# A change to a kernel

A Trainium2 kernel in raw Bass. Each change is traced through the code before it is run; then its result is given, and at the end why.

## The inputs

From the reference program:

~~~python
D_MODEL = 1024
BATCH = 1
SEQ = 256
DEPTH = 4
DEC_BATCH = 8
DEC_SEQ = 4
PAST_LEN = 2048
PAGE_SIZE = 128
N_MIXERS = 3
LAYER_MIXER = tuple(i % N_MIXERS for i in range(DEPTH))
N_GDN = LAYER_MIXER.count(0)
N_MLA = LAYER_MIXER.count(1)
N_MLSTM = LAYER_MIXER.count(2)
GDN_HEADS = D_MODEL // 128
GDN_DK = 128
GDN_DV = 128
GDN_CONV = 4
GDN_CHUNK = 64
GDN_QKV = GDN_HEADS * (2 * GDN_DK + GDN_DV)
GDN_Z = GDN_HEADS * GDN_DV
MLA_HEADS = D_MODEL // 128
MLA_NOPE = 128
MLA_ROPE = 64
MLA_V = 128
MLA_Q_RANK = 3 * D_MODEL // 8
MLA_KV_RANK = D_MODEL // 4
MLA_SCALE = (MLA_NOPE + MLA_ROPE) ** -0.5
ROPE_THETA = 10000.0
Q_BLOCK = 128
ML_HEADS = 4
ML_DK = D_MODEL // (2 * ML_HEADS)
ML_DV = D_MODEL // ML_HEADS
ML_CHUNK = 64
ML_QK = ML_HEADS * ML_DK
ML_V = ML_HEADS * ML_DV
D_FF = ((8 * D_MODEL // 3 + 127) // 128) * 128
EPS = 1e-6
kernel_name = 'hybrid_gdn_mla_mlstm_macaron_step'
~~~

The reference program's inputs, by name, type and shape:

~~~text
x_prompt: float32 [1, 256, 1024]
x_sample: float32 [8, 4, 1024]
state_gdn_S: float32 [2, 8, 8, 128, 128]
state_gdn_conv: float32 [2, 8, 3, 3072]
cache_mla_latent: float32 [1, 160, 128, 256]
cache_mla_rope: float32 [1, 160, 128, 64]
state_mlstm_C: float32 [1, 8, 4, 128, 256]
state_mlstm_n: float32 [1, 8, 4, 128]
state_mlstm_m: float32 [1, 8, 4]
page_table: int32 [8, 16]
norm_gains: float32 [4, 6, 1024]
w_ffn_up: float32 [4, 2, 1024, 5632]
w_ffn_down: float32 [4, 2, 2816, 1024]
gdn_w_in: float32 [2, 1024, 4112]
gdn_conv_w: float32 [2, 4, 3072]
gdn_a_log: float32 [2, 8]
gdn_dt_bias: float32 [2, 8]
gdn_norm_w: float32 [2, 128]
gdn_w_out: float32 [2, 1024, 1024]
mla_w_in: float32 [1, 1024, 704]
mla_q_norm: float32 [1, 384]
mla_kv_norm: float32 [1, 256]
mla_w_uq: float32 [1, 384, 1536]
mla_w_ukv: float32 [1, 256, 2048]
mla_w_out: float32 [1, 1024, 1024]
mlstm_w_in: float32 [1, 1024, 3080]
mlstm_i_bias: float32 [1, 4]
mlstm_f_bias: float32 [1, 4]
mlstm_w_out: float32 [1, 1024, 1024]
~~~

## The kernel

This version passes the check below. Parts that the changes do not touch are left out, as marked.

~~~python
from contextlib import ExitStack
import numpy as np
import concourse.bass as bass
from concourse import mybir
F32 = mybir.dt.float32
F32R = mybir.dt.float32r
I32 = mybir.dt.int32
ALU = mybir.AluOpType
ACT = mybir.ActivationFunctionType
AX = mybir.AxisListType
P = 128
D = 1024
KC = D // P
SEQ = 256
NB, NT = 8, 4
NS = NB * NT
T = SEQ + NS
# ... lines 18 to 23 left out
CH = 64
HG = 8
MH = 8
LH = 4
# ... lines 28 to 35 left out
UNIT = 2048
NRAW = 4
NSPL = 2
def tables():
    def pack(items):
        cols, at, n = [], {}, 0
# ... lines 42 to 47 left out
        return np.concatenate(cols, axis=1), at
# ... lines 49 to 67 left out
    seqcol = (np.arange(NS)[:, None] // NT == np.arange(NB)[None, :]).astype(np.float32)
    pickcol = np.zeros((P, 23), np.float32)
    pickcol[:, 15] = 1.0
    gdn += [("pickcol", pickcol), ("seq", np.tile(seqcol, (4, 1))), ("keep", rows(~start_g)), ("eye", np.eye(HG, dtype=np.float32)),
            ("pick", np.eye(HG, dtype=np.float32).reshape(HG, 2, 4).transpose(0, 2, 1).reshape(HG, 8))]
# ... lines 73 to 79 stand in the diff
    ang = (inv[:, None] * pos[None, :]).astype(np.float32)
    causal = np.where(i <= j, 0.0, NEG).astype(np.float32)
    own = np.full((NS, NB, NS), NEG, np.float32)
    for b in range(NB):
# ... lines 84 to 91 left out
SIGNALS = {
# ... lines 93 to 109 left out
        a_ev_a=40, a_ev_d=40, a_sp=8, a_spt=8, a_own_p=1, a_ce=1, a_wkt=4, a_cqn=3, a_ckv=1, a_cq_split=3, a_dve_seq=36,
        a_kr=1, a_q_cos=4, a_q=4, a_k=4, a_qz=1, a_qr2=1, a_olt=1, a_olf=2, a_s_hi=1,
        a_tok=1, a_pm=8, a_max=8, a_pn=8, a_o_low=8, a_o_split=1, a_own_m=1, a_own_s=1, a_smax=8,
        a_sol=8, a_cd=1, a_c=1, a_cb=2, a_po=1, a_so=1,
# ... lines 114 to 125 stand in the diff
DOWN_K = (6, 6, 5, 5)
NGAIN = DEPTH * 6 * KC
NCONV = 2 * 4 * (GQKV // P)
V_GAIN, V_CONV, V_GN = 0, NGAIN, NGAIN + NCONV
# ... lines 130 to 171 left out
def trunk(nc, a, subs):
# ... lines 173 to 187 left out
    def sem(name):
        name = place[here[0]][name][0] if name in place.get(here[0], {}) else name
        if name not in sems:
            sems[name] = ctx.enter_context(nc.semaphore(name))
        return sems[name]
    def before(name):
        return place[here[0]][name][1] if name in place.get(here[0], {}) else 0
    def once(eng, name, v):
        eng.wait_ge(sem(name), v + before(name))
    with ctx:
# ... lines 198 to 200 left out
        w_hi = [sb(f"w_hi{s}", [P, UNIT], F32R) for s in range(NSPL)]
        w_lo = [sb(f"w_lo{s}", [P, UNIT], F32R) for s in range(NSPL)]
        x = sb("x", [P, KC, T])
        xn_at = nc.sbuf_base
        xn_hi = sb("xn_hi", [P, KC, T], F32R)
        xn_lo = sb("xn_lo", [P, KC, T], F32R)
        base = sb("base", [P, 2 * P + CH])
        ident, swapped, ones = base[:, 0:P], base[:, CH:CH + P], base[:, P + CH:2 * P + CH]
        vec = sb("vec", [P, V_ALL])
        eps_t = sb("eps_t", [P, 4])
        rr = sb("rr", [P, 2, T])
# ... lines 212 to 217 stand in the diff
        mix_words = (nc.sbuf_usable_end - free_at) // 4
        def at(name, shape, word, dt=F32):
            assert word + int(np.prod(shape[1:])) <= mix_words, (name, mix_words)
            return nc.alloc_sbuf_tensor_at(name, shape, dt, offset=free_at + 4 * word)
# ... lines 222 to 227 left out
        hi_ready, lo_ready, unit_used = sem("hi_ready"), sem("lo_ready"), sem("unit_used")
# ... lines 229 to 238 left out
        def slot(u, i=0):
            return (u + sum(e + 2 <= u + (0 if isinstance(i, int) else 4) for e in entries)) % NSPL
# ... lines 241 to 248 left out
        def wview(buf, u):
            _, k, n = units[u]
            return buf[:, 0:k * n].rearrange("p (k n) -> p k n", k=k)
        def xin(t):
            return (y, sq, fbuf)[t][:].rearrange(("p k t -> p (k t)", "p a b t -> p (a b t)")[t == 2])[:, 0:D]
        def spread(buf, u):
            _, k, n = units[u]
# ... lines 256 to 262 left out
        def sp_unit(sp, u):
            if u >= NRAW:
                sp.wait_ge(lo_ready, u - NRAW + 1)
            if u == 0:
                sp.dma_start(wview(raw[0], 0)[:, 0:H], units[0][0][:, 0:H]).then_inc(sem("first_in"), 16)
                sp.dma_start(wview(raw[0], 0)[:, H:KC], units[0][0][:, H:KC]).then_inc(raw_in[0], 16)
                return
            sp.dma_start(wview(raw[u % NRAW], u), units[u][0]).then_inc(raw_in[u % NRAW], 16)
        def act_split(act, u, i=0):
# ... lines 272 to 275 left out
            if last_use > 0:
                act.wait_ge(unit_used, 4 * i + last_use)
# ... lines 278 to 292 left out
        def pe_unit(pe, u, outs, hi, lo, start, stop, i=0, ready=None, late=0, leave=None, first=0, middle=None):
            _, nk, n = units[u]
            pe.wait_ge(lo_ready, 4 * i + u + 1)
            wh, wl = wview(w_hi[slot(u, i)], u), wview(w_lo[slot(u, i)], u)
            for m, out in enumerate(outs):
                if late and m == 1:
                    pe.wait_ge(ln_done, late)
                elif middle is not None and m == 1:
                    middle()
                c = slice(m * P, min((m + 1) * P, n))
                for k in (*range(first, nk), *range(first)):
                    if ready is not None and m == 0:
                        ready(k)
                    st, sp_ = start and k == first, stop and k == (first - 1) % nk
                    pe.matmul(out, wh[:, k, c], hi(k), start=st, stop=False)
                    pe.matmul(out, wh[:, k, c], lo(k), start=False, stop=False)
                    last = pe.matmul(out, wl[:, k, c], hi(k), start=False, stop=sp_)
                if leave is not None and m == 0:
                    last.then_inc(half_used, 1)
                    pe_leave_part(pe, leave)
            last.then_inc(unit_used, 1)
# ... lines 314 to 358 left out
        def pe_filled(pe, u, bank, count, cols=T):
# ... lines 360 to 451 left out
        def pe_lead(pe, n):
# ... lines 453 to 457 left out
            def term(g, m, bank, hi, lo, stop):
                wh, wl = entry_weights(n, g)
# ... lines 460 to 532 left out
        def xn(part):
            return lambda k: part[:, k, :]
        def entry_weights(n, g):
            u = ubase[n] + g
            hi, lo = (second_hi, second_lo) if g else (w_hi[slot(u)], w_lo[slot(u)])
# ... lines 538 to 553 left out
        def pe_enter_unit(pe, n, outs, last_half_low=None):
            weights = [tuple(entry_weights(n, g)) for g in range(2)]
            for k in range(led(n), KC):
# ... lines 557 to 561 left out
                for g, out, c in outs:
                    hi, lo = weights[g]
# ... lines 564 to 600 left out
        def pe_out(pe, n, u0, hi, lo, ready, first=0):
# ... lines 602 to 611 left out
        def sp_ffn(sp, n):
            _, l, f = subs[n]
# ... lines 614 to 626 left out
        def pe_ffn(pe, n):
# ... lines 628 to 634 left out
            def pair(j, i, jj):
# ... lines 636 to 667 left out
        def act_ffn(act, n):
            u0, f0 = ubase[n], nffn[n] * PAIRS
            def pair(j, i, first=False, second=False):
# ... lines 671 to 700 left out
        def dve_ffn(dve, n):
            u0, f0 = ubase[n], nffn[n] * PAIRS
            def pair(j, i, first=False, second=False):
# ... lines 704 to 762 left out
        SP, PE, ACTE, DVE, POOL = {"ffn": sp_ffn}, {"ffn": pe_ffn}, {"ffn": act_ffn}, {"ffn": dve_ffn}, {}
        token_tiles = [(slice(0, P), a["x_prompt"][0, 0:P, :], a["y_prompt"][0, 0:P, :]),
                       (slice(P, 2 * P), a["x_prompt"][0, P:2 * P, :], a["y_prompt"][0, P:2 * P, :]),
                       (slice(SEQ, T), a["x_sample"].rearrange("b t d -> (b t) d"),
                        a["y_sample"].rearrange("b t d -> (b t) d"))]
        table = {k: v for k, (_, v) in TAB.items()}
        w = [0]
        def carve(name, shape):
            t = at(name, shape, w[0])
            w[0] += -(-int(np.prod(shape[1:])) // 8) * 8
            return t
        KDB = sq[0:NS, 4:8, :].rearrange("p k t -> p (k t)")[:, 0:NB * P].rearrange("p (b e) -> p b e", b=NB)
        if any(q[0] == "gdn" for q in subs):
# ... lines 776 to 788 left out
            CE, COLS = carve("g_ce", [P, 4, 18]), rr[:, 1, :]
# ... lines 790 to 845 left out
        smp = lambda v: v[..., SEQ:T]
        tile = lambda p: slice(p * P, (p + 1) * P)
        chunk = lambda p, e: slice(p * P + e * CH, p * P + e * CH + CH)
        LNB, GG, GB, SP_, AB = 0, 1, 2, 4, 6
# ... lines 850 to 852 left out
        DBANK, KQBANK, ZBANK, XBANK, XTBANK = ((2, 3), (4, 5)), (6, 7), (2, 6), (4, 5), (7, 3)
        TBANK, UBANK, WBANK = (1, 1, 1, 1, 1, 1, 4, 5), ((2, 4), (3, 7)), ((5, 6), (0, 2))
        SUBANK, QSBANK, AYBANK, OBANK = (4, 5), (2, 6), (3, 7), (2, 2, 4, 6, 3, 7)
        halves = lambda e: slice(e * CH, (e + 1) * CH)
        quarter = lambda q: slice(q * NS, (q + 1) * NS)
# ... lines 858 to 925 left out
                                   gt("seq")[:, :, None].to_broadcast([P, NB, P]), ALU.mult).then_inc(sem("g_ym"), 1)
# ... lines 927 to 1317 left out
        def act_gdn(act, n):
            gi, u0 = subs[n][2], ubase[n]
            by_token = lambda v: v.rearrange("p k (b t) -> p k b t", b=NB)
            def first_tap(i):
# ... lines 1322 to 1331 left out
                for k in range(2):
                    last = act.activation(cacc[:, slot_, k, 0:CW - 3], cbuf[:, slot_, k, 0:CW - 3], ACT.Copy,
                                          scale=vec[:, r + k:r + k + 1])
# ... lines 1335 to 1364 left out
            def first_high(g):
# ... lines 1366 to 1368 left out
                hi, _ = split_first(n, g)
# ... lines 1370 to 1379 left out
            def v_scaled(t):
                g, p = t // 4, t // 2 % 2
                once(act, "g_t", t + 1)
                for hh in range(4):
                    c = 8 * p + 4 * g + hh
                    last = act.activation(Vb[:, g, p, hh, :], psum[:, TBANK[t], hh * P:(hh + 1) * P], ACT.Copy,
                                          scale=CE[:, 0, c:c + 1])
# ... lines 1387 to 1446 left out
            seq, cnt = sem("g_act_seq"), [1]
# ... lines 1448 to 1471 left out
            def q_scaled(p):
                for g in range(2):
                    once(act, "g_qs", 2 * p + g + 1)
                    for hh in range(4):
                        c = 8 * p + 4 * g + hh
                        rows = slice(0, P) if p else halves(1 - g)
                        last = act.activation(O[rows, g, p, hh, :], psum[rows, QSBANK[g], hh * P:(hh + 1) * P], ACT.Copy,
                                              scale=CE[rows, 3, c:c + 1])
# ... lines 1480 to 1488 left out
            def normed(p, g):
                for hh in range(4):
                    c = 8 * p + 4 * g + hh
                    last = act.activation(O[:, g, p, hh, :], O[:, g, p, hh, :], ACT.Copy, scale=RO[:, c:c + 1])
                last.then_inc(sem("g_on"), 1)
# ... lines 1494 to 1533 left out
        def act_gates(act, part):
            seq = sem("g_act_seq")
# ... lines 1536 to 1559 left out
        def dve_gdn(dve, n):
            gi, u0 = subs[n][2], ubase[n]
            seq, cnt = sem("g_dve_seq"), [0]
# ... lines 1563 to 1601 left out
            dve.tensor_copy(smask_r[:], gt("smask")).then_inc(sem("g_tabr"), 1)
# ... lines 1603 to 1618 left out
            both = y[0:HG, SP_:SP_ + 2, :]
# ... lines 1620 to 1634 left out
                                      gt("eye")[:, None, :].to_broadcast([HG, 12, HG]), ALU.mult).then_inc(sem("g_egx"), 1)
# ... lines 1636 to 1695 left out
            def first_low(g):
                once(dve, "g_x", g + 1)
                hi, lo = split_first(n, g)
# ... lines 1699 to 1764 left out
            def gated(k):
                p, g = (None, None, 0, 0, 1, 1)[k], k % 2
                once(dve, "g_ot", max(k, 1) + 1)
                src = psum[:, OBANK[k], o_cols(k)]
# ... lines 1769 to 1841 left out
        def gates(dve, step):
            once(dve, "g_lnp", 1)
            once(dve, "g_alog", 1)
            both = y[0:HG, SP_:SP_ + 2, :]
# ... lines 1846 to 1853 left out
            dve.tensor_copy(gsm[:, 8:16, None], g4[:, :, NT - 1:NT]).then_inc(sem("g_gl"), 1)
            dve.tensor_tensor(rows8(GB), rows8(GG), rows8(LNB), ALU.add).then_inc(sem("g_rows"), 1)
        def gate_ends(dve):
# ... lines 1857 to 1861 left out
            dve.tensor_tensor(smp(ends).rearrange("h (b t) -> h b t", b=NB),
                              g4[:, :, NT - 1:NT].to_broadcast([HG, NB, NT]), g4, ALU.subtract).then_inc(sem("g_rows"), 1)
# ... lines 1864 to 1872 left out
        if any(q[0] == "mlstm" for q in subs):
            w[0] = 0
            LC = 256
# ... lines 1876 to 1889 stand in the diff
            nall, nout = carve("l_nall", [P, LH + NB * LH]), carve("l_nout", [LH + NB * LH, P])
            DN, RD, RS = carve("l_dn", [P, 2, LH]), carve("l_rd", [P, 2, LH]), carve("l_rs", [P, 3])
            gb, m0, mnew = carve("l_gb", [LH, 2]), carve("l_m0", [LH, NB]), carve("l_mnew", [LH, 1 + NB])
# ... lines 1893 to 1899 stand in the diff
            LFT = [lf[:, 512 * k:512 * k + 512].rearrange("p (h i) -> p h i", h=4) for k in range(4)]
            LFS = [lf[:, 2048 + P * g:2048 + P * g + P].rearrange("p (h i) -> p h i", h=4) for g in range(2)]
        def lt(name):
            o, n_, r = table["c_mlstm"][name]
            return ltab[0:r, o:o + n_]
        rows4 = lambda r: y[0:LH, r, :]
        LM, LWI, LNM, LWJ, LI, LB, LA, LMT = range(8)
# ... lines 1907 to 1917 stand in the diff
                sp_unit(sp, u)
            once(sp, "unit_used", u0)
            sp.dma_start(ltab[:], a["c_mlstm"]).then_inc(sem("l_tab_in"), 16)
# ... lines 1921 to 1932 left out
            for p in range(2):
                once(sp, "l_c_new", 16 * p + 16)
                for h in (2 * p, 2 * p + 1):
                    sp.dma_start(a["ml_C_s"][g, :, h].rearrange("b d e -> d b e"), Cin[h][:, :, 0:LC]
                                 ).then_inc(sem(("l_c0_saved", "l_c_out0")[h > 0]), 16)
# ... lines 1938 to 1940 left out
            for h in range(LH):
                sp.dma_start(a["ml_C_p"][g, 0, h], Cp[:, h, 0:LC]).then_inc(sem("l_c_out1"), 16)
# ... lines 1943 to 1954 left out
        def pool_mlstm(pool, n):
            once(pool, "l_qw", 1)
            pool.memset(QM[:], 0.0).then_inc(sem("l_zero"), 1)
            once(pool, "l_zero", 1)
# ... lines 1959 to 1972 stand in the diff
            once(pe, "l_tab_in", 80)
            pe.transpose(psum[:, 6, 0:NB * LH], nrow[:], ident[0:NB * LH, 0:NB * LH]).then_inc(sem("l_n_turned"), 1)
            for i in range(1, 8):
# ... lines 1976 to 1999 stand in the diff
            for h in (0, 1):
                ml_products(pe, h)
            o_tile(pe, n, 1, ())
# ... lines 2003 to 2027 left out
            pe.wait_ge(lo_ready, u0 + 14)
            wh, wl = wview(w_hi[slot(u0 + 13)], u0 + 13), wview(w_lo[slot(u0 + 13)], u0 + 13)
# ... lines 2030 to 2041 left out
            last.then_inc(unit_used, 1)
            once(pe, "l_nall", 1)
            pe.transpose(psum[0:LH + NB * LH, 7, 0:P], nall[:], ident).then_inc(sem("l_n_turned"), 1)
            pe_out(pe, n, u0 + 13, xn(xn_hi), xn(xn_lo), None, first=1)
# ... lines 2046 to 2071 stand in the diff
            wh, wl = wview(w_hi[slot(u)], u), wview(w_lo[slot(u)], u)
            out, c, pairs = psum[:, t % 2, 0:T], tile(t % 2), list(pairs)
            for k in range(KC):
                pe.matmul(out, wh[:, k, c], xn_hi[:, k, :], start=k == 0, stop=False)
                pe.matmul(out, wh[:, k, c], xn_lo[:, k, :], start=False, stop=False)
                last = pe.matmul(out, wl[:, k, c], xn_hi[:, k, :], start=False, stop=k == KC - 1)
                if k == KC - 1:
                    last.then_inc(unit_used if t % 2 else sem("l_zt"), 1)
                if k in ((1, 4, 7), (2, 6), (1, 5))[max(t - 5, 0)] and pairs:
                    ml_update(pe, pairs.pop(0))
        def ml_samples(pe):
            once(pe, "l_n0", 1)
            once(pe, "l_tabr", 1)
            bank = psum[:, 6, :]
            pe.matmul(bank[:, 0:NS], identL[:], smaskL[:], start=True, stop=False)
            for h in range(LH):
# ... lines 2088 to 2116 stand in the diff
                pe.matmul(psum[quarter(h), 7, 0:LC + 1], WSs[quarter(h), :], lvs[quarter(h), :], start=True, stop=False)
            once(pe, "l_qm", 1)
            for h in range(LH):
                once(pe, f"l_c_in{h}", 16)
            for b in range(NB):
                for h in range(LH):
                    last = pe.matmul(psum[quarter(h), 7, 0:LC + 1], QM[:, h, b, :], Cin[h][:, b, :], start=False,
                                     stop=b == NB - 1)
# ... lines 2125 to 2138 stand in the diff
                once(pe, "l_w", 4)
                once(pe, "l_st", 4)
                once(pe, "l_ones", 1)
            else:
# ... lines 2143 to 2149 left out
            last.then_inc(sem("l_num"), 1)
        def ml_keys_turned(pe, p):
# ... lines 2152 to 2154 left out
            last.then_inc(sem("l_kt"), 1)
        def ml_state(pe, h):
# ... lines 2157 to 2159 left out
            last.then_inc(sem("l_cp"), 1)
        def ml_turned(pe, k):
# ... lines 2162 to 2167 left out
            else:
                once(pe, "l_hs", 1)
                once(pe, "l_f", 1)
                for e in range(2):
                    last = pe.transpose(psum[:, 4, tile(e)], Hs[:, tile(e)], ident)
            last.then_inc(sem("l_ot"), 1)
# ... lines 2174 to 2191 stand in the diff
                    act.wait_ge(seq, before("l_act_seq") + 1)
                    act.activation(tmp4(2), tmp4(1), ACT.Ln, bias=ones[0:LH, 0:1]).then_inc(sem("l_lnp"), 1)
                elif i == 2:
                    act_split(act, u0 + 5)
# ... lines 2196 to 2202 stand in the diff
                else:
                    act.wait_ge(unit_used, u0 + 10 + t // 2)
                act.activation(lo[:, t, :], psum[:, t % 2, 0:T], ACT.Copy).then_inc(sem("l_o"), 1)
            def o_sigmoid(j):
# ... lines 2207 to 2211 left out
                act.activation(v, v, ACT.Sigmoid).then_inc(sem("l_sg"), 1)
            def weights(h):
                once(act, "l_d", h + 1)
                src = psum[:, 2 + h % 2, :]
                act.activation(WST[:, h, 0:SEQ], src[:, 0:SEQ], ACT.Exp, bias=LCOL[:, h:h + 1])
                act.activation(WST[:, h, SEQ:384], src[:, SEQ:384], ACT.Exp, bias=LCOL[:, LH + h:LH + h + 1]
                               ).then_inc(sem("l_w"), 1)
            def normed(it):
                once(act, "l_r", it + 1)
                for h in range(LH):
                    act.activation(Hn[:, it, h, :], psum[:, NBANK[it][h], 0:LC], ACT.Copy, scale=RD[:, it, h:h + 1]
# ... lines 2223 to 2230 stand in the diff
            weights(2)
            weights(3)
            act_split(act, u0 + 11)
            act.preload_act_table_set("sigmoid_and_others")
            o_sigmoid(0)
            once(act, "l_r_s", 1)
            act.activation(Hs[:], psum[:, 7, 0:LC], ACT.Copy, scale=RS[:, 2:3]).then_inc(sem("l_hs"), 1)
# ... lines 2238 to 2246 left out
            for h in range(LH):
                once(act, "l_cp", h + 1)
                act.activation(Cp[:, h, :], psum[:, CBANK[h], 0:LC + 1], ACT.Copy).then_inc(sem("l_cpe"), 1)
            o_sigmoid(2)
            def high(k):
                it, g = l_item(k)
                once(act, "l_f", k + 1)
                src, cols = (LFS[g], slice(SEQ, T)) if it is None else (LFT[2 * it + g], tile(it))
                act.activation(xn_hi[:, 4 * g:4 * g + 4, cols], src, ACT.Copy).then_inc(sem("l_o_hi"), 1)
            act.wait_ge(unit_used, u0 + 13)
# ... lines 2257 to 2262 left out
            for i in range(H):
# ... lines 2264 to 2269 left out
                if i == 0:
                    act.preload_act_table_set("natural_log_exp_and_others")
                    once(act, "l_n_turned", 2)
                    act.activation(nout[:], psum[0:LH + NB * LH, 7, 0:P], ACT.Copy).then_inc(sem("l_n_out"), 1)
# ... lines 2274 to 2276 left out
        def dve_mlstm(dve, n):
            u0 = ubase[n]
            seq, cnt = sem("l_dve_seq"), [0]
            def step(ins):
                cnt[0] += 1
                ins.then_inc(seq, 1)
                dve.wait_ge(seq, before("l_dve_seq") + cnt[0])
            def kq_normed(i):
                dve.wait_ge(unit_used, u0 + i + 2)
                dst = lkq[:, (LH + 2 * i) % (2 * LH):(LH + 2 * i) % (2 * LH) + 2, :]
# ... lines 2287 to 2292 stand in the diff
                else:
                    dve.wait_ge(unit_used, u0 + 13)
                dve.tensor_tensor(lo[:, t, :], psum[:, t % 2, 0:T], rr[:, 0, :], ALU.mult).then_inc(sem("l_o_last"), 1)
            dve_split(dve, u0 + 2)
            dve.memset(lv[:, :, :, LC:LC + 1], 1.0)
            dve.memset(lvs[:, LC:LC + 1], 1.0).then_inc(sem("l_ones"), 1)
# ... lines 2299 to 2305 stand in the diff
            kq_normed(0)
            dve.tensor_tensor(rows4(LI), psum[0:LH, 4, 0:T], rr[0:LH, 0, :], ALU.mult)
            step(dve.tensor_tensor(tmp4(0), psum[32:32 + LH, 4, 0:T], rr[32:32 + LH, 0, :], ALU.mult))
            dve.tensor_scalar(rows4(LI), rows4(LI), gb[:, 0:1], None, ALU.add)
            step(dve.tensor_scalar(tmp4(0), tmp4(0), gb[:, 1:2], None, ALU.add))
            dve.scalar_tensor_tensor(out=tmp4(1), in0=tmp4(0), scalar=-1.0, in1=tmp4(0), op0=ALU.mult,
                                     op1=ALU.max).then_inc(sem("l_abs"), 1)
# ... lines 2313 to 2315 left out
            last.then_inc(sem("l_n0"), 1)
            for i in range(8):
# ... lines 2318 to 2321 left out
                if i == 1:
# ... lines 2323 to 2336 left out
                    dve.tensor_copy(mnew[:, 1:], sq3(rows4(LMT))[:, :, NT - 1]).then_inc(sem("l_m_new"), 1)
                    dve.tensor_tensor(sq3(rows4(LWI)), m0[:, :, None].to_broadcast([LH, NB, NT]), sq3(rows4(LM)), ALU.subtract)
                    dve.tensor_tensor(rows4(LWJ)[:, 0:SEQ], rows4(LA)[:, 0:SEQ],
                                      rows4(LM)[:, SEQ - 1:SEQ].to_broadcast([LH, SEQ]), ALU.subtract)
# ... lines 2341 to 2360 stand in the diff
                                             ).then_inc(sem("l_c_new"), 1)
            def scores(h):
                once(dve, "l_kk", h + 1)
                once(dve, "l_w", h + 1)
                dve.tensor_tensor(WST[:, h, :], psum[:, 4 + h % 2, 0:384], WST[:, h, :], ALU.mult).then_inc(sem("l_st"), 1)
# ... lines 2366 to 2375 left out
            def keys(p):
                once(dve, "l_kt", p + 1)
                dve.tensor_tensor(LKD[:, p], psum[:, 2 + p, :].rearrange("q (h e) -> q h e", h=LH),
# ... lines 2379 to 2389 stand in the diff
            once(dve, "l_ns", 1)
            step(dve.tensor_copy(RS[:, 0:1], psum[:, 7, LC:LC + 1]))
            inverse_of(RS[:, 0:1], LCOL[:, EMCOL + 8:EMCOL + 9], RS[:, 2:3], "l_r_s")
            updated(range(0, 6))
# ... lines 2394 to 2404 left out
            def gated(k):
# ... lines 2406 to 2414 left out
                ins.then_inc(sem("l_f"), 1)
            def low(k):
                it, g = l_item(k)
                once(dve, "l_o_hi", k + 1)
                src, cols = (LFS[g], slice(SEQ, T)) if it is None else (LFT[2 * it + g], tile(it))
                dve.tensor_tensor(xn_lo[:, 4 * g:4 * g + 4, cols], src, xn_hi[:, 4 * g:4 * g + 4, cols].bitcast(F32),
                                  ALU.subtract).then_inc(sem("l_o_split"), 1)
# ... lines 2422 to 2441 left out
            last.then_inc(sem("l_nall"), 1)
# ... lines 2443 to 2497 left out
        LSLOTS, RSLOTS = 4, 3
# ... lines 2499 to 2507 left out
        def sp_mla(sp, n):
# ... lines 2509 to 2518 left out
            for b in range(NB):
# ... lines 2520 to 2525 left out
                for half in range(2):
                    at0 = b * NP + half * 8
                    _, found = nc.values_load_multi_w_load_instructions(
# ... lines 2529 to 2546 left out
        def pool_mla(pool, n):
# ... lines 2548 to 2550 left out
            for b in range(NB):
# ... lines 2552 to 2556 left out
                for half in range(2):
                    at0 = b * NP + half * 8
                    _, found = nc.values_load_multi_w_load_instructions(
# ... lines 2560 to 2565 left out
        def pe_mla(pe, n):
# ... lines 2567 to 2570 left out
            wh, wl = wview(w_hi[slot(u)], u), wview(w_lo[slot(u)], u)
# ... lines 2572 to 2598 left out
            for i in range(4):
# ... lines 2600 to 2606 left out
                wh, wl = wview(w_hi[slot(u)], u), wview(w_lo[slot(u)], u)
# ... lines 2608 to 2717 left out
        def pages_turned(pe, b):
            once(pe, f"a_lat_in{b % LSLOTS}", 16 * NP * (b // LSLOTS + 1))
            for f in range(10):
# ... lines 2721 to 2725 left out
                for j in range(4):
                    if f < 8:
                        src = page_at(b % LSLOTS, f // 2 * 4 + j)[:, f % 2 * P:(f % 2 + 1) * P]
                    else:
                        r = (f - 8) * 8 + 2 * j
                        src = ropes[b % RSLOTS][:, r:r + 2, :].rearrange("p j r -> p (j r)")
# ... lines 2732 to 2813 left out
        def act_mla(act, n):
            u0 = ubase[n]
            seq, cnt = sem("a_act_seq"), [0]
# ... lines 2817 to 2997 left out
            def masked(h):
                once(dve, "a_sc_done", h + 1)
                if h > 0:
                    once(dve, "a_p_turned", h)
                dve.tensor_tensor(pm, psum[:, 5, 0:384], at_("causal"), ALU.add).then_inc(sem("a_pm"), 1)
                once(dve, "a_pm", h + 1)
                dve.tensor_reduce(stat[:, 6:7], pm[:, 0:P], AX.X, ALU.max)
                step(dve.tensor_reduce(stat[:, 7:8], pm[:, P:384], AX.X, ALU.max))
                dve.tensor_scalar(stat[:, 0:2], stat[:, 6:8], -SCALE, None, ALU.mult).then_inc(sem("a_max"), 1)
# ... lines 3007 to 3081 left out
        for src, r0, cnt in ((a["norm_gains"].rearrange("l n (k p) -> (l n k) p", p=P), V_GAIN, NGAIN),
                             (a["gdn_conv_w"].rearrange("g j (k p) -> (g j k) p", p=P), V_CONV, NCONV),
                             (a["gdn_norm_w"], V_GN, 2),
                             (a["mla_q_norm"].rearrange("g (k p) -> (g k) p", p=P), V_QN, QR // P),
                             (a["mla_kv_norm"].rearrange("g (k p) -> (g k) p", p=P), V_KVN, KVR // P)):
# ... lines 3087 to 3289 left out
~~~

## The check

Each version is built for the chip and then run in the instruction-level simulator with its race detector on. The run must end, and the outputs must be finite and agree with the reference within bounds. A version can fail by a data race, a semaphore race, a deadlock, NaN or inf, wrong values, a read of memory that it has not written, or a refusal by the build. The simulator fills memory that was never written with NaN and refuses most reads of bytes that still belong to an earlier tile.

## Change 1, to the kernel above

~~~diff
--- before.py
+++ after.py
@@ -73,7 +73,8 @@
     tri = add(j <= i)
     mls = [("mask", np.concatenate([tri, 0 * tri, tri], axis=1)), ("smask", add(same_seq & (st_k <= st_i))),
            ("keep", rows(~start_m)), ("drop", rows(np.where(start_m, NEG, 0.0))),
-           ("eye", np.eye(LH, dtype=np.float32)), ("seq", np.tile(seqcol, (4, 1)))]
+           ("eye", np.eye(LH, dtype=np.float32)), ("seq", np.tile(seqcol, (4, 1))), ("both", np.eye(P, LH) + np.eye(P, LH, -32)),
+           ("pair", np.repeat([[1.0, 0.0], [0.0, 0.0]], (2 * NS, 2 * NS), axis=0))]
     half = ROPE // 2
     inv = (10000.0 ** (-np.arange(half, dtype=np.float32) / half)).astype(np.float32)
     pos = np.where(tok < SEQ, tok, PAST + (tok - SEQ) % NT).astype(np.float32)
@@ -114,12 +115,12 @@
     ),
     "mlstm": dict(
         l_tab_in=80, l_c_in0=16, l_c_in1=16, l_c_in2=16, l_c_in3=16, l_c_out0=48, l_c_out1=64, l_rows_out=64,
-        l_n_turned=2, l_col=1, l_sk=1, l_d=4, l_kk=4, l_ns=1, l_num=2, l_kt=2, l_cp=4, l_u=32, l_ot=5, l_zt=4,
-        l_kq=4, l_v=4, l_o=6, l_o_normed=3, l_o_last=2, l_act_seq=1, l_lnp=1, l_lwi=1, l_colx=1, l_ws=1, l_w=4, l_hs=1, l_hn=8, l_cpe=4, l_sg=4,
-        l_o_hi=6, l_n_out=1, l_c0_saved=16,
-        l_dve_seq=18, l_tabr=1, l_ones=1, l_abs=1, l_m_new=1, l_pre_rows=1, l_n0=1, l_vs=4, l_colc=1, l_qw=1, l_st_s=1,
-        l_kd_s=1, l_st=4, l_kd=2, l_r_s=1, l_r=2, l_c_new=32, l_nall=1, l_f=6, l_o_split=6,
-        l_zero=1, l_qm=1, l_vm=1,
+        l_n_turned=2, l_col=1, l_sk=1, l_sk3=1, l_d=4, l_kk=4, l_ns=1, l_num=2, l_kt=2, l_cp=4, l_u=32, l_ot=5, l_zt=4, l_v_turned=4,
+        l_kq=4, l_v=4, l_v3_hi=4, l_o=6, l_o_normed=3, l_o_last=2, l_act_seq=1, l_lnp=1, l_lwi=1, l_colx=1, l_ws=1, l_w=4, l_hs=1, l_hn=8, l_cpe=4, l_sg=4,
+        l_o_hi=6, l_n_out=1, l_c0_saved=16, l_k3_hi=2,
+        l_dve_seq=18, l_tabr=1, l_ones=1, l_abs=1, l_m_new=1, l_pre_rows=1, l_n0=1, l_vt=4, l_vs=4, l_v3=4, l_colc=1, l_qw=1, l_st_s=1,
+        l_k3f=1, l_k3=1, l_rows_hi=1, l_rows_low=1, l_rows=1, l_zeroed=1, l_st=4, l_kd=2, l_r_s=1, l_r=2, l_c_new=32, l_nall=1, l_f=6, l_o_split=6,
+        l_zero=1, l_qm=1, l_k3m=4,
     ),
 }
 MIXERS = ("gdn", "mla", "mlstm")
@@ -212,6 +213,7 @@
         y = sb("y", [P, KC, T])
         sq_at = nc.sbuf_base
         sq = sb("sq", [P, KC, T])
+        fbuf_at = nc.sbuf_base
         fbuf = sb("fbuf", [P, 2, 2, T])
         psum = ctx.enter_context(nc.psum_tensor("psum", [P, 8, 512], F32))
         free_at = -(-nc.sbuf_base // 64) * 64
@@ -1876,14 +1878,22 @@
             lkq = carve("l_kq", [P, 2 * LH, T])
             lv, lvs = carve("l_v", [P, 2, LH, LC + 1]), carve("l_vs", [P, LC + 1])
             lo = carve("l_o", [P, 2 * LH, T])
+            ltab_at = w[0]
             ltab = carve("l_tab", [P, TAB["c_mlstm"][0].shape[1]])
             Cin = [nc.alloc_sbuf_tensor_at("l_c0", [P, NB, LC + 1], F32, offset=sq_at)]
             Cin += [carve(f"l_c{h}", [P, NB, LC + 1]) for h in range(1, LH)]
+            qm_at = w[0]
             QM, qw = carve("l_qm", [P, LH, NB, NS]), carve("l_qw", [P, LH, NS])
-            Vm = carve("l_vm", [P, NB, LC + 1])
+            K3m = [nc.alloc_sbuf_tensor_at(f"l_k3m{q}", [P, NB, P], F32R, offset=free_at + 4 * at_word)
+                   for q, at_word in enumerate((w[0], w[0] + NB * P, qm_at))]
+            w[0] += 2 * NB * P
             WST, WSs = carve("l_w", [P, LH, 384]), carve("l_ws", [P, NS])
             Hs = carve("l_hs", [P, LC])
-            LKD, LKDs = carve("l_kd", [P, 2, LH, P]), carve("l_kds", [P, P])
+            kd_at = free_at + 4 * w[0]
+            LKD = carve("l_kd", [P, 2, LH, P])
+            both_rows = nc.alloc_sbuf_tensor_at("l_bothr", [32 + LH, 384], F32R, offset=kd_at)
+            K3f = nc.alloc_sbuf_tensor_at("l_k3f", [NS, LH, P], F32, offset=kd_at + 4 * 384)
+            K3 = nc.alloc_sbuf_tensor_at("l_k3", [P, LH, P], F32R, offset=fbuf_at)
             Cp = carve("l_cp", [P, LH, LC + 1])
             LCOL = carve("l_col", [P, 158])
             nrow = carve("l_nrow", [NB * LH, P])
@@ -1893,7 +1903,12 @@
             identL = nc.alloc_sbuf_tensor_at("l_identr", [P, P], F32R, offset=free_at + 4 * w[0])
             maskL = nc.alloc_sbuf_tensor_at("l_maskr", [P, 384], F32R, offset=free_at + 4 * (w[0] + P))
             smaskL = nc.alloc_sbuf_tensor_at("l_smaskr", [P, NS], F32R, offset=free_at + 4 * (w[0] + P + 384))
-            w[0] += P + 384 + NS
+            bothL = nc.alloc_sbuf_tensor_at("l_bothsel", [P, LH], F32R, offset=free_at + 4 * (w[0] + P + 384 + NS))
+            w[0] += P + 384 + NS + 8
+            LC2 = LC + 2
+            V3 = [nc.alloc_sbuf_tensor_at(f"l_v3{h}", [P, LC2], F32R, offset=free_at + 4 * (w[0] if h == 3 else ltab_at + (LC2 + 6) * h))
+                  for h in range(LH)]
+            w[0] += LC2 + 6
             assert w[0] <= mix_words, (w[0], mix_words)
             Hn = y[:].rearrange("p k t -> p (k t)")[:, 0:2048].rearrange("p (i h e) -> p i h e", i=2, h=LH)
             lf = lkq[:].rearrange("p k t -> p (k t)")
@@ -1907,11 +1922,12 @@
         LNT = LI
         tmp4 = lambda r: fbuf[0:LH, r // 2, r % 2, :]
         sq3 = lambda v: smp(v).rearrange("p (b t) -> p b t", b=NB)
-        ACOL, WJCOL, EMCOL = 0, 9, 18
-        WB = lambda: LCOL[:, 27:155].rearrange("p (h t) -> p h t", h=LH)
+        ACOL, WJCOL, EMCOL, W3COL, WBCOL = 0, 9, 17, 26, 30
+        WB = lambda: LCOL[:, WBCOL:WBCOL + LH * NS].rearrange("p (h t) -> p h t", h=LH)
         NBANK, CBANK, LOBANK = ((2, 3, 4, 5), (4, 5, 2, 3)), (4, 5, 2, 3), (4, 2, 6, 5, 3, 6)
         l_item = lambda k: ((0, 1, None)[k % 3], k // 3)
-        updated_state = lambda q: (2 * (q // (2 * NB)) + q % 2, q // 2 % NB)
+        updated_state = lambda q: (q // NB, q % NB)
+        k3_place = lambda h: K3m[h % 3]
         def sp_mlstm(sp, n):
             g, u0 = subs[n][2], ubase[n]
             for u in range(u0, u0 + NRAW):
@@ -1959,14 +1975,25 @@
             for b in range(NB):
                 last = pool.tensor_copy(QM[:, :, b, NT * b:NT * b + NT], qw[:, :, NT * b:NT * b + NT])
             last.then_inc(sem("l_qm"), 1)
-            once(pool, "l_vs", 4)
             pool.wait_ge(r_ready, 2 * n + 1)
-            pool.tensor_tensor(Vm[:], lvs[:, None, :].to_broadcast([P, NB, LC + 1]),
-                               lt("seq")[:, :, None].to_broadcast([P, NB, LC + 1]), ALU.mult).then_inc(sem("l_vm"), 1)
-            for j in range(3):
+            def masked(h):
+                pool.tensor_tensor(k3_place(h)[0:96], K3[0:96, h, None, :].bitcast(F32).to_broadcast([96, NB, P]),
+                                   lt("seq")[0:96, :, None].to_broadcast([96, NB, P]), ALU.mult).then_inc(sem("l_k3m"), 1)
+            def normed(j):
                 once(pool, "l_o", 2 * j + 2)
                 v = lo[:, 2 * j:2 * j + 2, :]
                 pool.tensor_tensor(v, v, rr[:, 0:1, :].to_broadcast([P, 2, T]), ALU.mult).then_inc(sem("l_o_normed"), 1)
+            once(pool, "l_k3", 1)
+            once(pool, "l_k3_hi", 2)
+            masked(0)
+            masked(1)
+            normed(0)
+            once(pool, "l_ns", 1)
+            masked(2)
+            normed(1)
+            once(pool, "l_u", NB)
+            masked(3)
+            normed(2)
         def pe_mlstm(pe, n):
             u0 = ubase[n]
             pe_enter(pe, n, [(0, psum[:, m, 0:T], tile(m)) for m in range(2)] + [(1, psum[0:32 + LH, 4, 0:T], slice(0, 32 + LH))])
@@ -1976,24 +2003,15 @@
                 if 2 <= i < 6:
                     once(pe, "l_kq", i - 1)
                 elif i >= 6:
-                    once(pe, "l_v", i - 5)
-                    once(pe, "l_vs", i - 5)
-                u, b = u0 + 1 + i, 2 * (i % 2)
-                if i < 4:
-                    pe_unit(pe, u, [psum[:, b, 0:T], psum[:, b + 1, 0:T]], xn(xn_hi), xn(xn_lo), True, True)
-                else:
-                    pe.wait_ge(lo_ready, u + 1)
-                    wh, wl = wview(w_hi[slot(u)], u), wview(w_lo[slot(u)], u)
-                    for t, (cols, _, _) in enumerate(token_tiles):
-                        out = psum[0:cols.stop - cols.start, b + t // 2, (t % 2) * LC:(t % 2 + 1) * LC]
-                        for k in range(KC):
-                            pe.matmul(out, xn_hi[:, k, cols], wh[:, k, :], start=k == 0, stop=False)
-                            pe.matmul(out, xn_hi[:, k, cols], wl[:, k, :], start=False, stop=False)
-                            last = pe.matmul(out, xn_lo[:, k, cols], wh[:, k, :], start=False, stop=k == KC - 1)
-                    last.then_inc(unit_used, 1)
+                    once(pe, "l_vt", i - 5)
+                b = 2 * (i % 2)
+                pe_unit(pe, u0 + 1 + i, [psum[:, b, 0:T], psum[:, b + 1, 0:T]], xn(xn_hi), xn(xn_lo), True, True)
                 if i == 3:
                     ml_columns(pe, n)
+                elif i >= 5:
+                    ml_values_turned(pe, i - 5)
             o_tile(pe, n, 0, ())
+            ml_values_turned(pe, LH - 1)
             ml_samples(pe)
             for h in (0, 1):
                 ml_decays(pe, h)
@@ -2046,26 +2064,34 @@
         def ml_columns(pe, n):
             once(pe, "l_pre_rows", 1)
             pe.wait_ge(r_ready, 2 * n + 1)
-            for p in range(2):
-                pe.matmul(psum[:, 7, 155 + p:156 + p], rr[0:1, 0, tile(p)], ones[0:1, 0:1], start=True, stop=True)
-            for h in range(LH):
-                pe.matmul(psum[quarter(h), 7, 157:158], smp(rr[0:1, 0, :]), ones[0:1, 0:1], start=True, stop=True)
-            for r, row in enumerate((LA, LWJ, LNT)):
-                c = 9 * r
+            for row, c in ((LA, ACOL), (LWJ, WJCOL), (LNT, EMCOL)):
                 for p in range(2):
                     pe.transpose(psum[:, 7, c + 4 * p:c + 4 * p + 4], rows4(row)[:, tile(p)], ident[0:LH, 0:LH])
-                for h in range(LH):
+                for h in range(LH if c != WJCOL else 0):
                     pe.matmul(psum[quarter(h), 7, c + 8:c + 9], smp(rows4(row)), lt("eye")[:, h:h + 1], start=True, stop=True)
+            for q in range(4):
+                pe.matmul(psum[quarter(q), 7, W3COL:W3COL + LH], smp(rows4(LWJ)), lt("eye"), start=True, stop=True)
             once(pe, "l_lwi", 1)
             for h in range(LH):
-                last = pe.matmul(psum[:, 7, 27 + NS * h:27 + NS * h + NS], lt("eye")[:, h:h + 1].to_broadcast([LH, P]),
+                last = pe.matmul(psum[:, 7, WBCOL + NS * h:WBCOL + NS * h + NS], lt("eye")[:, h:h + 1].to_broadcast([LH, P]),
                                  smp(rows4(LWI)), start=True, stop=True)
             last.then_inc(sem("l_col"), 1)
+        def ml_values_turned(pe, h):
+            once(pe, "l_vt", h + 1)
+            if h > 0:
+                once(pe, "l_v", h)
+                once(pe, "l_vs", h)
+                once(pe, "l_v3", h)
+            for e in range(2):
+                src = lo[:, 2 * h + e, :]
+                for t in range(2):
+                    pe.transpose(psum[:, 4, t * LC + e * P:t * LC + e * P + P], src[:, tile(t)], ident)
+                last = pe.transpose(psum[0:NS, 5, e * P:(e + 1) * P], smp(src), ident)
+            last.then_inc(sem("l_v_turned"), 1)
         def o_tile(pe, n, t, pairs):
             u = ubase[n] + 9 + t // 2
             if t < 2:
-                once(pe, "l_v", 3)
-                once(pe, "l_vs", 3)
+                once(pe, "l_vt", 3)
             else:
                 once(pe, "l_o", t - 1)
             pe.wait_ge(lo_ready, u + 1)
@@ -2088,29 +2114,34 @@
                 pe.matmul(bank[quarter(h), 0:NS], lt("eye")[:, h:h + 1].to_broadcast([LH, NS]), smp(rows4(LNM)),
                           start=False, stop=True)
             for h in range(LH):
-                pe.matmul(bank[quarter(h), NS:2 * NS], smp(lkq[:, h, :]), smp(lkq[:, LH + h, :]), start=True, stop=True)
+                last = pe.matmul(bank[quarter(h), NS:2 * NS], smp(lkq[:, h, :]), smp(lkq[:, LH + h, :]), start=True, stop=True)
+            last.then_inc(sem("l_sk"), 1)
+            once(pe, "l_colc", 1)
             for h in range(LH):
-                last = pe.matmul(bank[quarter(h), 2 * NS:2 * NS + P], smp(lkq[:, h, :]), ident, start=True, stop=True)
-            last.then_inc(sem("l_sk"), 1)
+                last = pe.transpose(psum[0:NS, 7, tile(h)], smp(lkq[:, h, :]), ident)
+            last.then_inc(sem("l_sk3"), 1)
         def ml_decays(pe, h):
             if h < 2:
-                once(pe, "l_v", 4)
-                once(pe, "l_vs", 4)
+                once(pe, "l_vt", 4)
+                once(pe, "l_rows", 1)
             else:
                 once(pe, "l_w", h - 1)
             bank = psum[:, 2 + h % 2, :]
-            one = lt("eye")[:, h:h + 1].to_broadcast([LH, P])
             pe.matmul(bank[:, 0:384], identL[:], maskL[:], start=True, stop=False)
-            pe.matmul(bank[:, 0:SEQ], one, rows4(LNM)[:, 0:SEQ], start=False, stop=False)
-            pe.matmul(bank[:, SEQ:384], one, rows4(LNM)[:, P:SEQ], start=False, stop=True).then_inc(sem("l_d"), 1)
+            pe.matmul(bank[:, 0:384], bothL[0:32 + LH, h:h + 1].to_broadcast([32 + LH, P]), both_rows[:], start=False, stop=True
+                      ).then_inc(sem("l_d"), 1)
         def ml_products(pe, h):
             if h >= 2:
                 once(pe, "l_st", h - 1)
+            else:
+                once(pe, "l_v", 4)
+                once(pe, "l_vs", 4)
+                once(pe, "l_v3", 4)
             bank = psum[:, 4 + h % 2, :]
             pe.matmul(bank[:, 0:SEQ], lkq[:, h, 0:P], lkq[:, LH + h, 0:SEQ], start=True, stop=True)
             pe.matmul(bank[:, SEQ:384], lkq[:, h, P:SEQ], lkq[:, LH + h, P:SEQ], start=True, stop=True).then_inc(sem("l_kk"), 1)
         def ml_sample_num(pe):
-            once(pe, "l_colc", 1)
+            once(pe, "l_k3f", 1)
             once(pe, "l_st_s", 1)
             once(pe, "l_ones", 1)
             for h in range(LH):
@@ -2125,14 +2156,15 @@
             last.then_inc(sem("l_ns"), 1)
         def ml_update(pe, j):
             if j == 0:
-                once(pe, "l_kd_s", 1)
-                once(pe, "l_vm", 1)
+                once(pe, "l_st_s", 1)
                 once(pe, "l_hs", 1)
-            else:
-                once(pe, "l_c_new", 2 * j)
             for q in (2 * j, 2 * j + 1):
                 h, b = updated_state(q)
-                pe.matmul(psum[:, 6 + q % 2, 0:LC + 1], LKDs[quarter(h), :], Vm[quarter(h), b, :], start=True, stop=True
+                if b == 0:
+                    once(pe, "l_k3m", h + 1)
+                if q >= 2:
+                    once(pe, "l_c_new", q - 1)
+                pe.matmul(psum[:, 6 + q % 2, 0:LC2], k3_place(h)[0:96, b, :], V3[h][0:96, :], start=True, stop=True
                           ).then_inc(sem("l_u"), 1)
         def ml_num(pe, it):
             if it == 0:
@@ -2174,18 +2206,19 @@
         def act_mlstm(act, n):
             u0 = ubase[n]
             seq = sem("l_act_seq")
+            def values(h):
+                once(act, "l_v_turned", h + 1)
+                act.activation(lv[:, :, h, 0:LC], psum[:, 4, :].rearrange("p (t e) -> p t e", t=2), ACT.Copy).then_inc(sem("l_v"), 1)
+                for q in range(2):
+                    act.activation(V3[h][quarter(q), 0:LC], psum[0:NS, 5, 0:LC], ACT.Copy)
+                act.activation(V3[h][0:96, LC:LC2], lt("pair")[0:96], ACT.Copy).then_inc(sem("l_v3_hi"), 1)
             act_split(act, u0 + 3)
             act_root(act, 2 * n)
             for i in range(1, 8):
                 if i not in (1, 3):
                     act_split(act, u0 + i + 2)
-                if i >= 4:
-                    act.wait_ge(unit_used, u0 + i + 2)
-                    once(act, "l_colc", 1)
-                    for t in range(2):
-                        last = act.activation(lv[:, t, i - 4, 0:LC], psum[:, 2 * (i % 2), t * LC:t * LC + LC], ACT.Copy,
-                                              scale=LCOL[:, 155 + t:156 + t])
-                    last.then_inc(sem("l_v"), 1)
+                if i >= 5:
+                    values(i - 5)
                 if i == 1:
                     once(act, "l_abs", 1)
                     act.activation(tmp4(1), tmp4(1), ACT.Exp, scale=-1.0).then_inc(seq, 1)
@@ -2196,7 +2229,8 @@
                     once(act, "l_pre_rows", 1)
                     act.activation(smp(rows4(LWI)), smp(rows4(LWI)), ACT.Exp).then_inc(sem("l_lwi"), 1)
                 elif i == 5:
-                    act.activation(LCOL[:, WJCOL:27], LCOL[:, WJCOL:27], ACT.Exp).then_inc(sem("l_colx"), 1)
+                    once(act, "l_colc", 1)
+                    act.activation(LCOL[:, WJCOL:WBCOL], LCOL[:, WJCOL:WBCOL], ACT.Exp).then_inc(sem("l_colx"), 1)
             def o_copy(t):
                 if t % 2 == 0:
                     once(act, "l_zt", t // 2 + 1)
@@ -2223,8 +2257,12 @@
                                    ).then_inc(sem("l_hn"), 1)
             act_split(act, u0 + 10)
             o_copy(0)
+            values(LH - 1)
             once(act, "l_sk", 1)
             act.activation(WSs[:], psum[:, 6, 0:NS], ACT.Exp, bias=LCOL[:, 8:9]).then_inc(sem("l_ws"), 1)
+            once(act, "l_k3f", 1)
+            act.activation(K3[0:NS], K3f[:], ACT.Copy).then_inc(sem("l_k3_hi"), 1)
+            act.activation(K3[quarter(2)], K3f[:], ACT.Copy).then_inc(sem("l_k3_hi"), 1)
             weights(0)
             weights(1)
             o_copy(1)
@@ -2287,6 +2325,11 @@
                 dve.scalar_tensor_tensor(out=dst, in0=psum[:, 2 * (i % 2):2 * (i % 2) + 2, 0:T], scalar=P ** -0.5 if i < 2 else 1.0,
                                          in1=rr[:, 0:1, :].to_broadcast([P, 2, T]), op0=ALU.mult, op1=ALU.mult
                                          ).then_inc(sem("l_kq"), 1)
+            def values_small(h):
+                once(dve, "l_v3_hi", h + 1)
+                dve.tensor_copy(lvs[quarter(h), 0:LC], psum[0:NS, 5, 0:LC]).then_inc(sem("l_vs"), 1)
+                dve.tensor_tensor(V3[h][quarter(2), 0:LC], psum[0:NS, 5, 0:LC], V3[h][0:NS, 0:LC].bitcast(F32), ALU.subtract
+                                  ).then_inc(sem("l_v3"), 1)
             def o_last(t):
                 if t == 6:
                     once(dve, "l_zt", 4)
@@ -2299,7 +2342,9 @@
             once(dve, "l_tab_in", 80)
             dve.tensor_copy(identL[:], ident)
             dve.tensor_copy(maskL[:], lt("mask"))
-            dve.tensor_copy(smaskL[:], lt("smask")).then_inc(sem("l_tabr"), 1)
+            dve.tensor_copy(smaskL[:], lt("smask"))
+            dve.tensor_copy(bothL[:], lt("both")).then_inc(sem("l_tabr"), 1)
+            dve.memset(both_rows[:].bitcast(F32), 0.0).then_inc(sem("l_zeroed"), 1)
             dve_split(dve, u0 + 3)
             dve.wait_ge(unit_used, u0 + 2)
             dve.wait_ge(r_ready, 2 * n + 1)
@@ -2341,20 +2386,30 @@
                     dve.tensor_tensor(sq3(rows4(LWJ)), sq3(rows4(LA)),
                                       sq3(rows4(LM))[:, :, NT - 1:NT].to_broadcast([LH, NB, NT]), ALU.subtract
                                       ).then_inc(sem("l_pre_rows"), 1)
+                    once(dve, "l_zeroed", 1)
+                    dve.tensor_copy(both_rows[0:LH, 0:SEQ], rows4(LNM)[:, 0:SEQ]).then_inc(sem("l_rows_hi"), 1)
+                    once(dve, "l_rows_hi", 1)
+                    dve.tensor_tensor(both_rows[32:32 + LH, 0:SEQ], rows4(LNM)[:, 0:SEQ], both_rows[0:LH, 0:SEQ].bitcast(F32),
+                                      ALU.subtract).then_inc(sem("l_rows_low"), 1)
+                    once(dve, "l_rows_low", 1)
+                    dve.tensor_copy(both_rows[:, SEQ:384], both_rows[:, P:SEQ].bitcast(F32)).then_inc(sem("l_rows"), 1)
                 elif i == 4:
                     once(dve, "l_col", 1)
-                    dve.tensor_copy(LCOL[:], psum[:, 7, 0:158]).then_inc(sem("l_colc"), 1)
+                    dve.tensor_copy(LCOL[:], psum[:, 7, 0:WBCOL + LH * NS]).then_inc(sem("l_colc"), 1)
                     once(dve, "l_colc", 1)
                     once(dve, "l_kq", 2)
                     dve.tensor_tensor(qw[:], smp(lkq[:, LH:2 * LH, :]), WB(), ALU.mult).then_inc(sem("l_qw"), 1)
                 if i >= 4:
+                    h = i - 4
                     dve.wait_ge(unit_used, u0 + i + 2)
-                    dve.tensor_scalar(lvs[quarter(i - 4), 0:LC], psum[0:NS, 2 * (i % 2) + 1, 0:LC], LCOL[0:NS, 157:158], None,
-                                      ALU.mult).then_inc(sem("l_vs"), 1)
+                    dve.tensor_tensor(lo[:, 2 * h:2 * h + 2, :], psum[:, 2 * (i % 2):2 * (i % 2) + 2, 0:T],
+                                      rr[:, 0:1, :].to_broadcast([P, 2, T]), ALU.mult).then_inc(sem("l_vt"), 1)
+                if i >= 5:
+                    values_small(i - 5)
             def updated(qs):
                 for q in qs:
                     h, b = updated_state(q)
-                    c = 27 + NS * h + NT * b + NT - 1
+                    c = WBCOL + NS * h + NT * b + NT - 1
                     once(dve, "l_u", q + 1)
                     dve.scalar_tensor_tensor(out=Cin[h][:, b, :], in0=Cin[h][:, b, :], scalar=LCOL[:, c:c + 1],
                                              in1=psum[:, 6 + q % 2, 0:LC + 1], op0=ALU.mult, op1=ALU.add
@@ -2379,11 +2434,15 @@
                                   LCOL[:, WJCOL + LH * p:WJCOL + LH * p + LH, None].to_broadcast([P, LH, P]), ALU.mult
                                   ).then_inc(sem("l_kd"), 1)
             dve_split(dve, u0 + 10)
+            values_small(LH - 1)
+            once(dve, "l_colx", 1)
+            once(dve, "l_sk3", 1)
+            dve.tensor_tensor(K3f[:], psum[0:NS, 7, :].rearrange("p (h e) -> p h e", h=LH),
+                              LCOL[0:NS, W3COL:W3COL + LH, None].to_broadcast([NS, LH, P]), ALU.mult).then_inc(sem("l_k3f"), 1)
             once(dve, "l_ws", 1)
-            once(dve, "l_colx", 1)
             dve.tensor_tensor(WSs[:], psum[:, 6, NS:2 * NS], WSs[:], ALU.mult).then_inc(sem("l_st_s"), 1)
-            dve.tensor_scalar(LKDs[:], psum[:, 6, 2 * NS:2 * NS + P], LCOL[:, WJCOL + 8:WJCOL + 9], None, ALU.mult
-                              ).then_inc(sem("l_kd_s"), 1)
+            once(dve, "l_k3_hi", 1)
+            dve.tensor_tensor(K3[quarter(1)], K3f[:], K3[0:NS].bitcast(F32), ALU.subtract).then_inc(sem("l_k3"), 1)
             for h in range(LH):
                 scores(h)
             dve_split(dve, u0 + 11)
~~~

### Trace

1. The diff, hunk by hunk.
- Tables: `mls` gains "both" (128×4) and "pair" (128×2), so `ltab` grows by 6 columns.
- SIGNALS: adds l_sk3, l_v_turned, l_v3_hi, l_k3_hi, l_vt, l_v3, l_k3f, l_k3, l_rows*, l_zeroed, l_k3m; drops l_kd_s, l_vm.
- Layout: `K3m[0..1]` replace `Vm`; `K3m[2]` aliases `QM`; `both_rows` and `K3f` alias `LKD`; `K3` aliases `fbuf`; `V3[0..2]` alias the start of `ltab`; `V3[3]` and `bothL` are new.
- Columns: EMCOL 17, W3COL 26, WBCOL 30; `updated_state` becomes head-major.
- Pool: `masked(h)` fills `K3m`.
- PE: values via `pe_unit`, then `ml_values_turned` into banks 4, 5; key transposes into bank 7; `ml_decays` uses `both_rows`; `ml_update` contracts 96 rows.
- ACT: `values(h)`, K3 copies.
- DVE: `values_small`, `both_rows`, `l_vt`, `K3f`, K3 low part.

2. Columns and counts. ACOL covers 0..8, WJ 9..16, EM 17..25, W3 26..29, WB 30..157; `psum[:, 7, 0:158]` fits `LCOL` [P,158], and every column has a writer in `ml_columns`. The Exp covers 9..29. l_k3_hi has 2 increments, l_k3m 4, l_v_turned 4 (i=5,6,7 and one after), l_vt 4. All agree with SIGNALS.

3. Do `V3[0..2]` overwrite live tables? They start at words 0, 264, 528 of `ltab` and end at 786. Row-table widths are set in left-out lines; "mask" is 384, "smask" 32, and two T-wide row tables would end at 416+576=992, past 786, leaving "eye", "seq", "both", "pair" intact. Mask and smask are copied by DVE up to `l_tabr`; keep and drop are read in left-out lines at i==1. The first V3 write follows l_v_turned=1, after `l_vt`=1, a later DVE increment, and PE's waits on l_pre_rows. The table readers lie before that chain.

4. Banks 4 and 5 between ACT and DVE. In `values(h)` ACT reads bank 4 (l_v), then bank 5 twice, then increments l_v3_hi on the "pair" copy. `values_small` starts with `once(dve, "l_v3_hi", h + 1)`, so DVE's bank 5 reads come after that increment. PE refills for h+1 after `l_v`, `l_vs`, `l_v3` reach h+1. The earlier gate reads of bank 4 are DVE instructions before l_pre_rows. `ml_products` h=0,1 waits on all three at 4. This pair of banks is guarded.

5. Deadlock over the loop? PE i=5: waits l_vt 1, which DVE gives at i=4 after l_col (PE i=3) and unit u0+5. PE i=6 waits l_vt 1, then l_vt 2, l_v 1, l_vs 1, l_v3 1; ACT runs `values(0)` at i=5 and DVE `values_small(0)` at i=5. PE needs lo_ready u0+8 for i=6: ACT splits u0+7 at i=5 before `values(0)`. For i=7 ACT splits u0+8 at i=6 before `values(1)`. `o_tile(0)` needs unit u0+9, split at i=7 before `values(2)`. `act_split(u0+10)` needs unit u0+8, PE's i=7. No cycle forms in the printed lines. At the tail, PE `ml_sample_num` needs l_k3f, l_st_s; DVE `scores` needs l_kk, given earlier by PE; pool `masked(3)` needs l_u 8, and PE at q=24 needs l_k3m 4, after `normed(1)` with l_o 4. Pairs per tile are in left-out lines; pair 12 comes late.

6. Does `lo` as value staging collide with the gate copies? DVE writes `lo[:, 2h:2h+2]` (l_vt); PE transposes read it; ACT's `o_copy(0)` writes `lo[:, 0]`. It waits l_zt 1, an increment from `o_tile(0)`, issued on PE after `ml_values_turned(0..2)`. The Trainium skill, "TensorE: Matmul & The Clock Gate", states that matmuls start and end in program order, so those reads are complete. `lo[:, 6:8]` is read by `ml_values_turned(3)` and rewritten by `o_last` much later, behind l_zt 4. Ordered.

7. Bank 7 in `ml_samples`. The new transposes wait `l_colc`, the DVE copy out of bank 7. `ml_sample_num` rewrites bank 7 after l_k3f. Both directions have a wait.

8. Bank 6: ACT against PE and DVE. l_sk now fires on the last kq matmul; ACT reads `psum[:, 6, 0:NS]`, DVE reads after l_ws. No later PE write to bank 6 until `ml_update`, which waits l_st_s and l_hs. The nrow transpose in bank 6 is covered by l_n0. Safe.

9. `K3` over `fbuf`. [P,4,128] is 512 words of 1152, overlapping `tmp4(0)` and `tmp4(1)`. Those are used at i==1, before l_pre_rows. K3 writes wait l_k3f, downstream of l_colx and l_col. Pool reads K3[0:96] after l_k3 and l_k3_hi 2: quarters 0, 2 from ACT, quarter 1 from DVE, all written. Later use of `fbuf` by the next sublayer follows l_u, which follows l_k3m 4.

10. `both_rows` and `K3f` over `LKD`. `both_rows` is memset, written after l_zeroed, chained by l_rows_hi, l_rows_low, l_rows. PE reads it in `ml_decays` up to h=3. `keys(p)` writes `LKD` after l_kt, a PE increment in `ml_keys_turned`, whose position lies in left-out lines; `scores(3)` on DVE waits l_w 4, after l_d 4, and precedes it in the printed order. `K3f` readers: ACT's second copy precedes `weights(0)` on ACT, whose l_w DVE waits for; DVE's own l_k3 read is followed by many waits. Does the previous contents matter at the memset? It follows l_tab_in. Covered as far as printed.

11. `K3m[2]` over `QM`: 1024 words each. `masked(2)` waits l_ns, the last reader of `QM`. `masked(3)` rewrites `K3m[0]` after `l_u` reaches 8, the reads q=0..7. Closed by those two waits.

12. Does `ml_update` keep banks 6/7 apart? q waits `l_c_new` q−1, so q−2, the same bank's previous reader, is done. Output 258 columns, DVE reads 257. V3 rows 0..95: columns 0:256 from ACT (quarters 0, 1) and DVE (quarter 2), columns 256:258 from "pair". The product is Khi·Vhi + Klo·Vhi + Khi·Vlo; "pair" gives 1 on rows 0..63 and 0 on 64..95, so the n column is Khi+Klo. PE has waited l_v3 4, which follows l_v3_hi 4. `sp_mlstm` waits l_c_new 16 for heads 0,1 and 32 for 2,3, which the head-major order still meets.

13. Values. `rr[:, 0, :]` scales per token on all partitions, as in `kq_normed`. "both" has ones at (h,h) and (32+h,h), summing hi and low rows; columns 256:384 copy tokens 128:256. `EMCOL + 8` is 25, written by the quarter matmuls. The "eye" matmul gives W3[token,h] in all quarters.

14. Operand legality. The K3 subtraction has both SBUF inputs at partition 0; the `both_rows` subtraction likewise; the V3 subtraction has one PSUM input. Pool touches no PSUM. Accesses over 96 partitions start at 0. Space: `Vm` 2056 becomes 2048, `LKDs` −128, +8+264+~8, net about +144 words; the total cannot be formed. Float32r buffers aliased onto float32 tables, and the memset through a bitcast, are builder matters on which the Trainium skill does not say.

15. Weighing. No printed line gives a certain fault. The riskiest accesses are the aliased ones: `masked(2)` over `QM`, closed by `once(pool, "l_ns", 1)`, and `V3` over `ltab`, closed by the l_vt chain. Residual risks are a race in left-out code around `LKD` or the tables, and a space or float32r refusal. The forecast is a pass.

Verdict before the run: it passes the check (chance of passing: 62 in 100).

### Result

The version passed the check.

## Why change 1 passed

A near version failed with a data race:

~~~text
PsumBankConflict: PSUM bank conflict (core 0): Activation READ(psum) and the earlier DVE READ(psum) both use PSUM bank 5, partitions 0-31, and nothing orders them: the earlier instruction is DVE instruction #1187 and engine Activation is only synchronized with DVE instructions through #1184.
Prior Instruction I-24494 : DVE TensorCopy wait:S[mix13]>=11 out=[dt.float32@l_vs_122_set:[[257, 32], [1, 256]]] in=[dt.float32@psum_set+2560:[[4096, 32], [1, 256]]]  update:S[mix42]++1
Current Instruction I-21148 : ACT Activation out=[dt.float32r@l_v30_156_set:[[258, 32], [1, 256]]] in=[dt.float32@psum_set+2560:[[4096, 32], [1, 256]], 0, 1, 0] func=ActivationFunctionType.Copy 
~~~

From that version to this one:

~~~diff
--- before.py
+++ after.py
@@ -2327,7 +2327,6 @@
                                          ).then_inc(sem("l_kq"), 1)
             def values_small(h):
-                once(dve, "l_v_turned", h + 1)
+                once(dve, "l_v3_hi", h + 1)
                 dve.tensor_copy(lvs[quarter(h), 0:LC], psum[0:NS, 5, 0:LC]).then_inc(sem("l_vs"), 1)
-                once(dve, "l_v3_hi", h + 1)
                 dve.tensor_tensor(V3[h][quarter(2), 0:LC], psum[0:NS, 5, 0:LC], V3[h][0:NS, 0:LC].bitcast(F32), ALU.subtract
                                   ).then_inc(sem("l_v3"), 1)
~~~

The most exposed place is PSUM bank 5, partitions 0-31. The change gives it two readers on different engines after each `ml_values_turned(pe, h)`. ACT's `values(h)` copies `psum[0:NS, 5, 0:LC]` twice into `V3[h]`; DVE's `values_small(h)` reads it for `lvs` and again for the low part.

The rule comes from the Trainium skill, "PSUM — Partial Sum Buffer": two engines on one bank and 32-partition quadrant at once raise a collision error, a read against a read included. The message applies the same rule.

In the near version `values_small` began with `once(dve, "l_v_turned", h + 1)`, the same signal that releases ACT. The `lvs` copy was therefore free to overlap ACT's copies. The message names that pair: I-24494, the DVE TensorCopy into `l_vs`, and I-21148, the ACT Copy into `l_v30`, both at `psum_set+2560`, which is 5 × 512, bank 5.

This version puts `once(dve, "l_v3_hi", h + 1)` ahead of both DVE reads. ACT gives `l_v3_hi` on its "pair" copy, queued behind its two bank 5 copies on a strict FIFO queue. In the other direction, ACT's next reads wait for `l_v_turned`, which PE gives only after `l_vs` and `l_v3` count both DVE reads of the previous head. The same overlap on a chip is not run; the skill page reports wrong data and status 1004 for it.

The trace in hindsight. Step 4 decided it: it quoted `once(dve, "l_v3_hi", h + 1)` at the head of `values_small`, the line the near version had lower down.

Step 14 is right in "net about +144 words". `LKDs` saves 128 and `Vm` to `K3m` saves 8; `bothL` adds 8, `V3[3]` 264, and `ltab` about 8: about +144 would need these to sum so, and they do, so the figure stands. 

Steps 3, 5 and 10 rested partly on left-out lines: table widths and readers, pairs per tile, the place of `keys`. The pass settles those, the space total and the float32r aliasing for the build and the simulator only.

When a change gives one PSUM bank and quadrant readers on both ScalarE and VectorE, check that one reader is ordered behind the other before its first read, as by a wait on the other's increment or on a signal that another engine gives behind such a wait; waiting on the same TensorE signal orders neither against the other.
